# A change to a kernel

A Trainium2 kernel in Tile. Each change is traced through the code before it is run; then its result is given, and at the end why.

## The inputs

From the reference program:

~~~python
D_MODEL = 1024
BATCH = 1
SEQ = 512
DEPTH = 2
GRID_W = 64
CTX_LEN = 256
N_MIXERS = 2
N_CONV_LAYERS = (DEPTH + N_MIXERS - 1) // N_MIXERS
N_ATTN_LAYERS = DEPTH // N_MIXERS
HEAD_DIM = 128
N_HEADS = D_MODEL // HEAD_DIM
N_KV_HEADS = N_HEADS // 4
GQA_GROUP = N_HEADS // N_KV_HEADS
QKV_DIM = (N_HEADS + 2 * N_KV_HEADS) * HEAD_DIM
ROPE_THETA = 10000.0
ROPE_FREQS = HEAD_DIM // 4
Q_BLOCK = 128
D_FF = 2816
CONV_WIDTH = 3
N_SUBLAYERS = 3
N_MOD = 3
NORM_EPS = 1e-6
MACARON_WEIGHT = 0.5
kernel_name = "hybrid_conv_gqa_macaron_dit"
_drawn_inputs = setup_inputs
def setup_inputs(seed: int = 0) -> dict:
    key = jax.random.key(seed)
    ks = jax.random.split(key, 20)
    d, f = D_MODEL, D_FF
    nrm = jax.random.normal
    return {
        "x": nrm(ks[0], (BATCH, SEQ, d), jnp.float32),
        "c": nrm(ks[1], (BATCH, d), jnp.float32),
        "ctx": nrm(ks[2], (BATCH, CTX_LEN, d), jnp.float32),
        "c_ctx": nrm(ks[3], (d,), jnp.float32),
        "ada_w": nrm(ks[4], (DEPTH, d, N_SUBLAYERS * N_MOD * d), jnp.float32) * (0.5 * d ** -0.5),
        "ada_b": nrm(ks[5], (DEPTH, N_SUBLAYERS * N_MOD * d), jnp.float32) * 0.02,
        "norm_g": 1.0 + 0.02 * nrm(ks[6], (DEPTH, N_SUBLAYERS, d), jnp.float32),
        "final_g": 1.0 + 0.02 * nrm(ks[7], (d,), jnp.float32),
        "ffn_w_in": nrm(ks[8], (DEPTH, 2, d, 2 * f), jnp.float32) * d ** -0.5,
        "ffn_w_out": nrm(ks[9], (DEPTH, 2, f, d), jnp.float32) * f ** -0.5,
        "conv_w_in": nrm(ks[10], (N_CONV_LAYERS, d, 3 * d), jnp.float32) * d ** -0.5,
        "conv_w": nrm(ks[11], (N_CONV_LAYERS, CONV_WIDTH, d), jnp.float32) * CONV_WIDTH ** -0.5,
        "conv_w_out": nrm(ks[12], (N_CONV_LAYERS, d, d), jnp.float32) * d ** -0.5,
        "attn_w_qkv": nrm(ks[13], (N_ATTN_LAYERS, d, QKV_DIM), jnp.float32) * d ** -0.5,
        "attn_q_g": 1.0 + 0.02 * nrm(ks[14], (N_ATTN_LAYERS, HEAD_DIM), jnp.float32),
        "attn_k_g": 1.0 + 0.02 * nrm(ks[15], (N_ATTN_LAYERS, HEAD_DIM), jnp.float32),
        "attn_w_o": nrm(ks[16], (N_ATTN_LAYERS, N_HEADS * HEAD_DIM, d), jnp.float32) * (N_HEADS * HEAD_DIM) ** -0.5,
    }
def setup_inputs(seed=0):
    import zlib
    import numpy as np
    out = dict(_drawn_inputs(seed))
    spreads = {}
    factors = {'ctx': 5.278, 'norm_g': 4.064, 'final_g': 2.861, 'attn_q_g': 8.0, 'attn_k_g': 8.0}
    for name, (base, spread) in spreads.items():
        noise = np.random.default_rng([zlib.crc32(name.encode()), seed]).standard_normal(out[name].shape)
        drawn = base * np.exp(spread * noise) if base else spread * noise
        out[name] = __import__('jax').numpy.asarray(drawn.astype(out[name].dtype))
    for name, factor in factors.items():
        out[name] = (out[name] * factor).astype(out[name].dtype)
    return out
~~~

## The kernel

This version passes the check below. Parts that the changes do not touch are left out, as marked.

~~~python
import numpy as np
from contextlib import ExitStack, contextmanager
from types import SimpleNamespace
import concourse.bass as bass
import concourse.tile as tile
from concourse import mybir
from concourse._compat import with_exitstack
from concourse.masks import make_identity
F32 = mybir.dt.float32
F32R = mybir.dt.float32r
BF16 = mybir.dt.bfloat16
AF = mybir.ActivationFunctionType
ALU = mybir.AluOpType
AX = mybir.AxisListType
PSUM = bass.MemoryType.PSUM
P = 128
D = 1024
KC = D // P
F = 2816
FC = F // P
NL = 512
NX = 256
NT = NL + NX
NH = NT // 2
HEADS = 8
KVH = 2
HD = 128
EPS = 1e-6
GRID_W = 64
# ... lines 30 to 36 stand in the diff
LAT, CTX = 0, 1
BOTH = ((0, NL), (NL, NX))
HALVES = ((0, NL // 2), (NL // 2, NL // 2))
TOKENS = ((0, NH), (NH, NH))
ORDERED = {mybir.EngineType.PE, mybir.EngineType.SP}
CHAIN_ORDERED = {mybir.EngineType.DVE}
BOOT_ORDERED = {mybir.EngineType.DVE, mybir.EngineType.Activation}
VECTORS = (("cvec", 2 * KC), ("ada_b", 18 * KC), ("norm_g", 6 * KC), ("final_g", KC), ("conv_w", 3 * KC), ("attn_q_g", 2), ("attn_k_g", 2))
LN_EXP = "natural_log_exp_and_others"
RAWS = 5
GD_TAGS = ("g1", "g2", "c22")
GRANULES = 8
AHEAD = 3
WO_EARLY = 2
PRODUCTS = {"M1": ("A11", "B11", "A"), "M2": ("A12", "B21", "B"), "M3": ("S4", "B22", "C"), "M4": ("A22", "T4", "A"),
            "M5": ("S1", "T1", "C"), "M6": ("S2", "T2", "A"), "M7": ("S3", "T3", "A")}
T_SLOTS = {"B11": (0, 1), "B21": (2, 3), "B12": (4, 5), "T4": (4, 5), "T1": (6, 7), "B22": (8, 9), "T2": (10, 11), "T3": (12, 13)}
F_SLOTS = {(0, 0): 12, (1, 0): 13, (0, 1): 10, (1, 1): 11}
HELD_AFTER_T = ((6, 7), (10, 11), (8, 9))
LAST_T_SLOTS = {"B11": (0, 1), "B21": (2, 3), "B12": (6, 7), "T4": (6, 7), "T1": (8, 13), "B22": (9, 10), "T2": (11, 12), "T3": (4, 5)}
LAST_F_SLOTS = {(0, 0): 4, (1, 0): 5, (0, 1): 11, (1, 1): 12}
HELD_AFTER_LAST_T = ((8, 13), (11, 12), (9, 10))
HELD_AFTER_HEADS = ((6, 7), (9, 10))
def segments(off, n):
    out = []
    if off < NL:
        out.append((LAT, off, min(off + n, NL) - off))
    if off + n > NL:
        out.append((CTX, max(off, NL), off + n - max(off, NL)))
    return out
def product_order(count, parts, direct, boot=False):
    ends = {}
    at = 0
    for pi, n in enumerate(parts):
        at += n
        ends[at - 1] = pi
    order = []
    def done(c):
        if c in ends:
            order.append((ends[c], "out"))
    if boot:
        order += [(c, half + k) for half, k in ("00", "01", "10") for c in range(direct)]
        order += [(c, "11") for c in range(direct)]
    else:
        order += [(c, h + k) for h in "01" for c in range(2) for k in "01"]
        for c in range(2, direct):
            order += [(c, "10"), (c, "00"), (c, "11"), (c, "01")]
    order += [(direct, m) for m in ("M1", "M2")]
    for c in range(direct):
        done(c)
    order += [(direct, m) for m in ("M5", "M6")]
    for c in range(direct + 1, count):
        order += [(c, "M1"), (c, "M2"), (c - 1, "M7"), (c, "M5"), (c, "M6"), (c - 1, "M4")]
        if c == count - 1:
            order.append((c, "M7"))
        order.append((c - 1, "M3"))
        done(c - 1)
    order += [(count - 1, "M4"), (count - 1, "M3")]
    done(count - 1)
    return order
@with_exitstack
def backbone(ctx: ExitStack, tc: tile.TileContext, a: dict, out: bass.AP):
# ... lines 99 to 101 left out
    xp = ctx.enter_context(tc.tile_pool(name="xp", bufs=1))
    tmp = ctx.enter_context(tc.tile_pool(name="tmp", bufs=4))
    wp = ctx.enter_context(tc.tile_pool(name="wp", bufs=3))
# ... lines 105 to 108 left out
    def psum(**tags):
        with ExitStack() as st:
            for tag, n in tags.items():
# ... lines 112 to 120 left out
    vec, at = {}, 0
# ... lines 122 to 142 left out
    bias = ctile("bias", [P, BOOT_DIRECT, 2, 2])
    def slot(n, shape, name, dt=F32R):
# ... lines 145 to 165 left out
                t = wp.tile([P, D], F32, name=f"raw{n}", tag="raw", bufs=RAWS)[:, : u * k * P]
# ... lines 167 to 189 left out
    def place(n, where, k):
# ... lines 191 to 194 left out
        elif where[0] == "home":
            return [t[:, : k * P].rearrange("p (k c) -> p k c", c=P) for t in homes[where[1]]()]
        else:
            key, pair, j = where
            if key + str(pair) not in held_tiles:
                held_tiles[key + str(pair)] = [slot(s, [3, D // 2], f"{key}{s}") for s in pair]
            return [t[:, j, : k * P].rearrange("p (k c) -> p k c", c=P) for t in held_tiles[key + str(pair)]]
        return [t[:, z, : k * P].rearrange("p (k c) -> p k c", c=P) for z in range(2)]
    def w_fill(most=1 << 30):
        end = state["next"] + most
        while state["next"] < min(len(stream), end):
# ... lines 206 to 240 left out
    def add_plain(raw, u, ks, where=None, event=None, pinned=False):
# ... lines 242 to 251 left out
    def add_out(w, k0, npart, held=None, key="", events=(None, None), home=lambda m: None, pinned=lambda m: False):
        for m in range(0, KC, 2):
            n = raw_add(w[:, m : m + 2, k0 : k0 + npart, :], (2, npart), 2)
            for u in range(2):
                mm = m + u
                if held and mm // 3 < len(held):
                    add_plain(n, u, slice(0, npart), (key, held[mm // 3], mm % 3), events[mm // 3], pinned(mm))
                else:
                    add_plain(n, u, slice(0, npart), home(mm), None, pinned(mm))
    def add_products(key, sources, order, parts, direct, out_w, held, home=lambda c, kh: None, between=None):
        raw = {}
        seen = set()
        def need(c, which):
            if (c, which) not in raw:
                raw[c, which] = raw_add(sources[c][which], (1, KC), 2 if c < direct else 1)
        for c, which in ((0, 0), (0, 1), (1, 0), (1, 1)):
            need(c, which)
        for c, m in order:
            if m == "out":
                last = c == len(parts) - 1
                outs = out_w(c)
                add_out(*outs, held=held if last else None, key=f"{key}held", events=((key, "M5"), (key, "M6"), (key, "M3")))
                continue
            for which in range(2):
                need(c, which)
            if (c, m) == (0, "10") and between:
                between()
            if c >= direct:
                add_product(raw[c, 0], raw[c, 1], m)
            elif (c, m[1]) not in seen:
                seen.add((c, m[1]))
                k0 = 4 * int(m[1])
                for which in range(2):
                    where = home(c, int(m[1]))
                    add_plain(raw[c, which], 0, slice(k0, k0 + 4), where and ("home", (*where, which)))
    def add_product(g, u, m):
        def quad(q):
            return raw_tiles[g if q < 2 else u][0][:, 0, slice(4 * (q % 2), 4 * (q % 2) + 4)]
        def sub(o, x, y):
            dve.tensor_tensor(out=quad(o), in0=quad(x), in1=quad(y), op=ALU.subtract)
        def make(dh, dl):
            if m == "M1":
                split(dh, dl, quad(0))
            elif m == "M2":
                split(dh, dl, quad(1))
            elif m == "M5":
                sub(0, 0, 2)
                dve.tensor_tensor(out=quad(2), in0=quad(2), in1=quad(3), op=ALU.add)
                split(dh, dl, quad(2))
            elif m == "M6":
                sub(2, 3, 0)
                split(dh, dl, quad(2))
            elif m == "M7":
                split(dh, dl, quad(0))
            elif m == "M4":
                split(dh, dl, quad(3))
            else:
                sub(1, 1, 2)
                split(dh, dl, quad(1))
# ... lines 311 to 317 stand in the diff
        conv_pairs += [((j, 0), (j, 1)), ((j + 1, 0), (j + 1, 1)), ((j, 2), (j + 1, 2))]
    def starts(parts):
        out = [0]
        for n in parts:
            out.append(out[-1] + n)
        return out
    boot_raws = {}
# ... lines 325 to 335 stand in the diff
        ffn_products(0, 0, lambda c, kh: ("late", c) if kh and c < 2 else None, gate_raws)
        sources = [[a["conv_w_in"][j][:, u] for j, u in pair] for pair in conv_pairs]
        add_products("c01", sources, conv_order, (6, 6), CONV_DIRECT, lambda p: (a["conv_w_out"], 4 * p, 4), HELD_AFTER_T)
        ffn_products(0, 2)
        ffn_products(1, 0)
        add_units(a["attn_w_qkv"][0], lambda u, k0: ("slot", 12 + u, 4) if k0 else None, ("f10", "M7"))
        for t in range(1, 5):
            add_units(a["attn_w_qkv"][t])
        n = [raw_add(a["attn_w_qkv"][5][:, u : u + 1], (1, KC), 2) for u in range(2)]
        for q in range(4):
            add_plain(n[q // 2], 0, slice(4 * (q % 2), 4 * (q % 2) + 4))
        early = range(4, 4 + WO_EARLY)
        add_out(a["attn_w_o"], 0, 4, home=lambda m: ("home", ("wo", m - 4)) if m in early else None, pinned=lambda m: m >= 2)
        add_out(a["attn_w_o"], 4, 4, HELD_AFTER_HEADS, "oheld", ("head5", "head7"), pinned=lambda m: m < 6)
        ffn_products(1, 2)
    w_list()
    silu_c = ctile("silu_c", [P, KC, 2])
    ada_tasks = []
    ada_done = set()
    boot_tiles = {}
    def ada_setup(bp):
        act.activation(silu_c, cvec, AF.Sigmoid)
        dve.tensor_mul(silu_c, silu_c, cvec)
        wide = boot_tiles["silu"] = bp.tile([P, KC, 32], F32, name="silu_p", tag="silu_p")
        dve.memset(wide, 0.0)
        dve.tensor_copy(wide[:, :, :2], silu_c)
        ident = boot_tiles["ident"] = bp.tile([P, P], F32, name="identb", tag="identb")
        make_identity(nc, ident)
        boot_tiles["sums"] = bp.tile([P, 4, 2], F32, name="ads", tag="ads")
    def ada_put(i, hm, src_ps, vs):
        ks = slice(4 * (hm % 2), 4 * (hm % 2) + 4)
        to = slice(vs.start, vs.stop)
        bias = ada_b[:, i, hm // 2, ks].unsqueeze(2).to_broadcast((P, 4, len(vs)))
        dve.tensor_tensor(out=mods[i][:, hm // 2, ks, to], in0=src_ps[:, :, to], in1=bias, op=ALU.add)
    def ada_load(i, hm, places):
# ... lines 371 to 377 left out
    def ada_direct(i, hm, loaded, tag, turned="S"):
# ... lines 379 to 392 left out
        sums = boot_tiles["sums"]
        dve.tensor_reduce(out=sums, in_=pt.rearrange("p j (g c) -> p j c g", g=4)[:, :, :2, :], axis=AX.X, op=ALU.add)
        ada_put(i, hm, sums, range(2))
# ... lines 396 to 423 left out
    def ada_list():
        tasks = [(i, hm) for i in range(2) for hm in range(18) if i or hm > 5]
        at = 0
        for key, end in ADA_BY.items():
            steps = []
            for kh in range(2):
                steps += [lambda kh=kh: silu_load(kh)] + [rest] * 3
                for t in range(at, end):
# ... lines 432 to 436 left out
            at = end
    def bg_start(key, pool, order, direct, total):
        first, last = 10 if key == "c01" else 12, 7 * (total - 2 - direct) - 1
        n = room = 0
        for c, m in order:
            if m == "out":
                room += KC * OUT_SHARE * (first <= n < last)
            elif c >= direct:
                n += 1
                room += first <= n <= last
        pace.update(n=0, done=0, first=first, room=room, used=0, steps=sum(t < ADA_BY.get(key, 30) for t, _ in ada_tasks))
        ahead.update(pool=pool, depth={"c01": 2, "f00": 4}.get(key, 5), limit=KC * ADA_BY.get(key, 30), start=ahead.get("limit", 0))
# ... lines 449 to 583 left out
    def opening(i, s):
        rs = {}
        def rstd(grp, parts):
            rs[grp] = norm_rstd(grp, *parts)
# ... lines 588 to 627 left out
        def sums(which, p):
            if which == "T1":
                minus(full[0, 0], full[0, 1], full[0, 0], p)
            elif which == "T2":
                minus(full[0, 0], full[1, 1], full[0, 0], p)
            elif which == "T3":
                if p == 0:
                    full["T3"] = gp.tile([P, 4, geo.half], F32, name="fT3", tag="G1")
                minus(full["T3"], full[1, 1], full[0, 1], p)
            else:
                if p == 0:
                    full["T4"] = gp.tile([P, 4, geo.half], F32, name="fT4", tag="G3")
                minus(full["T4"], full[1, 0], full[0, 0], p)
        def sum_parted(which, p):
# ... lines 642 to 651 left out
        def parts(tok):
            rs["parts", tok] = norm_parts(geo.tokens[tok])
        def root(tok):
            rstd(geo.tokens[tok], rs["parts", tok])
        def root_sum(tok):
            rs["sum", tok] = root_of(*rs["parts", tok], geo.tokens[tok][1])
# ... lines 658 to 666 left out
        return dict(rs=rs, evict=evict, start=start, early=early, shift_columns=shift_columns, squares=squares, square=square, square_sum=square_sum, fill=w_fill, parts=parts, root=root, root_sum=root_sum, root_rest=root_rest, normed=normed, modulated=modulated, parted=parted, sums=sums, sum_parted=sum_parted)
    def mm3(ps, wh, wl, xh, xl, first, last, **kw):
        pe.matmul(ps, wh, xh, start=first, stop=False, **kw)
        pe.matmul(ps, wh, xl, start=False, stop=False, **kw)
        pe.matmul(ps, wl, xh, start=False, stop=last, **kw)
# ... lines 672 to 688 left out
    def project(grp, units, ps, interleave=False, mid=None, hooks={}):
        off, n = grp
        up = list(zip(units, ps))
        order = [(k, q) for k in range(KC) for q in up] if interleave else [(k, q) for q in up for k in range(KC)]
        for q, (k, (unit, p)) in enumerate(order):
            hook = hooks.get(q, mid if 2 * q == len(order) else None)
# ... lines 695 to 705 left out
    def out_steps(groups, passes, gh, gl, npart, after, alloc, width, scarce=0):
# ... lines 707 to 721 left out
        held = []
        major = width == 3
        for m0 in range(0, KC, width):
            ms = range(m0, min(m0 + width, KC))
            units = [w_ahead(scarce) if scarce else w_get() for _ in ms]
            if after:
                run(passes[0], ms, units, major)
                held.append((ms, units))
                for m in ms:
                    sq_add(m, passes[0])
# ... lines 732 to 743 left out
        if after:
            in_order()
            steps = iter(after(passes[0], norm_parts(passes[0])))
            flat = [(m, u) for ms, units in held for m, u in zip(ms, units)]
            n2 = 1 if width == 3 else 2
            behind = PASS_STEPS[n2]
            for j in range(0, KC, n2):
                ms, units = zip(*flat[j : j + n2])
                run(passes[1], ms, units, False)
                for what, n in behind.get(j, ()):
# ... lines 754 to 758 left out
                    else:
                        for m in n:
                            sq_add(m, passes[1])
# ... lines 762 to 765 left out
            pending.extend(after(passes[1], norm_parts(passes[1])))
# ... lines 767 to 770 left out
    def out_close(gh, gl, npart, op, narrow=False):
# ... lines 772 to 784 left out
        held = []
        for m0 in range(0, KC, 3):
# ... lines 787 to 789 left out
            held += zip(ms, units)
# ... lines 791 to 795 left out
        op["parts"](0)
# ... lines 797 to 799 left out
                  5: [("modulated", 1, 0, 1), ("parted", 1, 0, 0, "lo"), ("parted", 1, 0, 1, "hi"), ("squares", 1, [4])], 6: [("parted", 1, 0, 1, "lo"), ("squares", 1, [5])], 7: [("squares", 1, [6])]}
        if narrow:
            behind = NARROW
        for m, unit in held:
            run(two, [m], [unit])
            for name, *args in behind.get(m, ()):
                op[name](*args)
        w_done()
        held_tiles.clear()
    NARROW = {0: [("squares", 1, [0])], 1: [("root", 0), ("square", 1, 1), ("normed", 0, 0, 0), ("modulated", 0, 0, 0, "odd")],
              2: [("parted", 0, 0, 0, "hi"), ("normed", 0, 0, 1), ("modulated", 0, 0, 1, "odd"), ("parted", 0, 0, 0, "lo"), ("square_sum", 1, 1)],
              3: [("parted", 0, 0, 1, "hi"), ("normed", 1, 0, 0), ("modulated", 1, 0, 0, "odd"), ("parted", 0, 0, 1, "lo"), ("square", 1, 2)],
              4: [("parted", 1, 0, 0, "hi"), ("normed", 1, 0, 1), ("modulated", 1, 0, 1, "odd"), ("square_sum", 1, 2), ("parted", 1, 0, 0, "lo"), ("square", 1, 3)],
              5: [("parted", 1, 0, 1, "hi"), ("square_sum", 1, 3), ("square", 1, 4), ("parted", 1, 0, 1, "lo"), ("square", 1, 5)],
              6: [("square_sum", 1, 4), ("square", 1, 6), ("square_sum", 1, 5)], 7: [("square", 1, 7), ("square_sum", 1, 6), ("square_sum", 1, 7), ("parts", 1)]}
    LAST_OPENING = {(0, 0): [("fill", 2)], (2, 1): [("root", 1), ("normed", 0, 1, 0), ("modulated", 0, 1, 0, "odd"), ("parted", 0, 1, 0, "hi"), ("normed", 0, 1, 1)],
                    (2, 2): [("modulated", 0, 1, 1, "odd"), ("parted", 0, 1, 0, "lo"), ("parted", 0, 1, 1, "hi"), ("normed", 1, 1, 0)],
                    (2, 3): [("modulated", 1, 1, 0, "odd"), ("parted", 0, 1, 1, "lo"), ("parted", 1, 1, 0, "hi"), ("normed", 1, 1, 1)],
                    (3, 0): [("modulated", 1, 1, 1, "odd"), ("parted", 1, 1, 0, "lo"), ("parted", 1, 1, 1, "hi")]}
    OPENING = {(0, 0): [("squares", 1, [7])], (0, 2): [("parts", 1)], (2, 0): [("root", 1)],
               (2, 1): [("normed", 0, 1, 0), ("modulated", 0, 1, 0, "short"), ("parted", 0, 1, 0, "hi"), ("normed", 0, 1, 1)],
               (2, 2): [("modulated", 0, 1, 1, "short"), ("parted", 0, 1, 0, "lo"), ("parted", 0, 1, 1, "hi"), ("normed", 1, 1, 0)],
               (2, 3): [("modulated", 1, 1, 0, "short"), ("parted", 0, 1, 1, "lo"), ("parted", 1, 1, 0, "hi"), ("normed", 1, 1, 1)],
               (3, 0): [("modulated", 1, 1, 1, "short"), ("parted", 1, 1, 0, "lo"), ("parted", 1, 1, 1, "hi")],
               (3, 1): [("parted", 1, 1, 1, "lo")], (4, 1): [("evict",)], (4, 2): [("sums", "T1", 0)], (4, 3): [("sums", "T1", 1)], (5, 0): [("sum_parted", "T1", 0)],
               (5, 1): [("sum_parted", "T1", 1)], (5, 3): [("sums", "T2", 0)], (6, 0): [("sums", "T2", 1)], (6, 2): [("sums", "T3", 0), ("sums", "T3", 1)]}
    def opening_hooks(op, count, last=False):
        def do(items):
            def go():
                for name, *args in items:
                    op[name](*args)
            return go
        items = OPENING
        if last:
            items = {at: what for at, what in OPENING.items() if at not in ((0, 0), (0, 2), (2, 0), (6, 2))} | LAST_OPENING
# ... lines 835 to 840 stand in the diff
            hooks[8] = do([("sums", "T3", 0), ("sums", "T3", 1)] * last + [("sum_parted", "T2", 0), ("sum_parted", "T2", 1)])
            hooks[10] = do([("sums", "T4", 0), ("sums", "T4", 1), ("sum_parted", "T3", 0), ("sum_parted", "T3", 1), ("sum_parted", "T4", 0), ("sum_parted", "T4", 1)])
        return hooks
    def out_phase(*args):
        for _ in out_steps(*args):
            pass
    def gated(gp, count, width, per, tags):
        got = []
        for z in "hl":
            chunks = []
            for f in range(0, count, per):
                t = gp.tile([P, per, width], F32R, name=f"g{z}{f}", tag=tags(z, f // per))
                chunks += [t[:, q, :] for q in range(per)]
            got.append(chunks)
        return got
    behind_outs = []
    def products(gp, key, order, parts, direct, chunk, straight, out_args, after, passes, hooks, hold):
        live = {}
        at = starts(parts)
        total = at[-1]
        pairs = [0]
        bg_start(key, stage["aw"], order, direct, total)
        def directly(n, c, m):
            half, kh = int(m[0]), int(m[1])
            st = live.setdefault(c, {"taken": {}, "used": {}})
            if kh not in st["taken"]:
                mark = len(taken)
                st[kh] = [w_get(0) for _ in range(2)]
                st["taken"][kh] = taken[mark:]
                del taken[mark:]
            if kh == 0:
                st["ps", half] = [ptile(t, (P, T[f"B1{half + 1}"][0].shape[-1])) for t in ("BS" if pairs[0] == 3 and key != "f00" else "AC")]
                pairs[0] += 1
            xh, xl = T[f"B{kh + 1}{half + 1}"]
            for k in range(4):
                for (wh, wl), ps in zip(st[kh], st["ps", half]):
                    mm3(ps, wh[:, k, :], wl[:, k, :], xh[:, k, :], xl[:, k, :], kh == 0 and k == 0, kh == 1 and k == 3)
                if (n, k) in hooks:
                    hooks[n, k]()
                if k == 2 and half and (key != "f00" or n in (9, 10)):
# ... lines 881 to 885 left out
            if kh == 1:
                evictions.append(lambda ps=st["ps", half]: straight(c, half, ps))
                if n not in hold:
                    evict()
        def product(c, m, scarce):
# ... lines 891 to 901 left out
            if c == total - 1:
                traced.add((key, m))
# ... lines 904 to 911 left out
            elif m == "M6":
                st["g2"] = qp.tile([P, geo.half], F32, name="g2", tag="g2", bufs=2)
                act.activation(st["g2"], ps, AF.Copy)
                chunk(c, "c11", st)
            elif m == "M7":
                dve.tensor_tensor(out=st["c22"], in0=ps, in1=st["c22"], op=ALU.add)
                chunk(c, "c22", st)
            elif m == "M4":
                chunk(c, "c21", st)
            else:
                dve.tensor_tensor(out=st["g2"], in0=ps, in1=st["g2"], op=ALU.add)
                chunk(c, "c12", st)
                live.pop(c)
        steps = [n for n, (c, m) in enumerate(order) if m != "out" and c < direct]
        scarce = AHEAD if key == "f12" else 0
        for n, (c, m) in enumerate(order):
            if (c, m) == (1, "out"):
                scarce = 0
            if m == "out":
                last = c == len(parts) - 1
                if last and isinstance(after, dict):
                    out_close(*out_args(c), after)
                elif last and after == "end":
                    out_last(*out_args(c), gp)
                else:
                    out_phase(geo.groups, passes, *out_args(c), after if last else None, out_banks, 3, scarce)
                    if n in hooks:
                        hooks[n]()
                    for go in behind_outs:
                        go()
                    behind_outs.clear()
            elif c < direct:
                directly(n, c, m)
            else:
                product(c, m, scarce)
                bg()
            if n in hooks and m != "out":
                hooks[n]()
            if n == (steps[-1] + 2 if key == "f00" else steps[-1]):
                free_order()
    def ffn(gp, i, s, after, passes, hooks, boot=None):
        st_g, came = {}, {}
        parts = FFN_PARTS
# ... lines 955 to 961 stand in the diff
                st_g[p] = gated(gp, parts[p], 2 * geo.half, 2, lambda z, q: f"G{'hl'.index(z) * 2 + q}")
            return [x[f - at[p]] for x in st_g[p]]
        def chunk(f, what, st):
            if what == "c11":
                act.activation(st["g1"], st["g1"], AF.Silu)
            elif what == "c21":
                g1 = st["g1"]
                dve.tensor_mul(g1, g1, st["A"])
                gh, gl = g_of(f)
                split(gh[:, : geo.half], gl[:, : geo.half], g1)
            elif what == "c12":
                g2 = st["g2"]
                sig = act.activation(g2, g2, AF.Silu)
                if f == FC - 1:
                    tc.keep_in_program_order(sig)
                dve.tensor_mul(g2, g2, st["c22"])
                gh, gl = g_of(f)
                split(gh[:, geo.half :], gl[:, geo.half :], g2)
        def normed_late(f, ps):
            came[f] = [qp.tile([P, geo.half], F32, name="gd", tag=GD_TAGS[f], bufs=2) for _ in range(2)]
            for t, p in zip(came[f], reversed(ps)):
                dve.tensor_mul(t, p, boot["rs"][geo.tokens[0]])
                yield
        def shifted_late(f, ps):
            (up, t), (c0, c1) = came.pop(f), (bias[:, f, z, :] for z in range(2))
            for c, p in zip((c0, c1), ps):
                dve.tensor_copy(c, p[:, geo.half :])
            yield
            act.activation(t, t, AF.Silu, bias=c0[:, LAT : LAT + 1])
            yield
            dve.scalar_tensor_tensor(out=t, in0=up, scalar=c1[:, LAT : LAT + 1], in1=t, op0=ALU.add, op1=ALU.mult)
            yield
            yield from g_parts(f, 0, t)
        def g_parts(f, half, t):
            off, n = geo.tokens[half]
            def go():
                gh, gl = g_of(f)
                act.activation(gh[:, off : off + n], t, AF.Copy)
                yield
                dve.tensor_tensor(out=gl[:, off : off + n], in0=t, in1=gh[:, off : off + n].bitcast(F32), op=ALU.subtract)
            if f < 2:
                yield from go()
            else:
                behind_outs.append(lambda: list(go()))
        def straight(f, half, ps):
            if f == half == 0:
                gates.append(lambda: gate_vec(i, s, True))
            if boot and not half:
                yield from normed_late(f, ps)
                return
            if boot:
                yield from shifted_late(f, ps)
            tag = GD_TAGS[f] if boot else "c22" if f == 2 else f"g{1 + half}"
            t = qp.tile([P, geo.half], F32, name="gd", tag=tag, bufs=2)
            act.activation(t, ps[0][:, : geo.half], AF.Silu)
            yield
            dve.tensor_mul(t, t, ps[1][:, : geo.half])
            yield
            yield from g_parts(f, half, t)
# ... lines 1021 to 1027 stand in the diff
            p = j // 4
            if p not in st_z:
                st_z[p] = gated(gp, 4, NT, 2, lambda z, q: f"G{'hl'.index(z) * 2 + q}")
            return [x[j % 4] for x in st_z[p]]
        LATP, CTXP = 1, NL + 3
        def u_at(off):
            return LATP + off if off < NL else CTXP + off - NL
        def mixed(j, off, n):
            u, q = us[j], u_at(off)
            y = tmp.tile([P, NL], F32, name="cy", tag="t")[:, :n]
            act.activation(y, u[:, q - 1 : q - 1 + n], AF.Copy, scale=conv_k[:, 0, j : j + 1])
            dve.scalar_tensor_tensor(out=y, in0=u[:, q : q + n], scalar=conv_k[:, 1, j : j + 1], in1=y, op0=ALU.mult, op1=ALU.add)
            dve.scalar_tensor_tensor(out=y, in0=u[:, q + 1 : q + 1 + n], scalar=conv_k[:, 2, j : j + 1], in1=y, op0=ALU.mult, op1=ALU.add)
            return y
        def gate_out(j, half, b):
            off, n = TOKENS[half]
            zh, zl = z_of(j)
            for v, o, w in segments(off, n):
                y = mixed(j, o, w)
                dve.tensor_mul(y, y, b[:, o - off : o - off + w])
                split(zh[:, o : o + w], zl[:, o : o + w], y)
        def chunk(c, what, st):
            jj, kind = divmod(c, 3)
            j = 2 * jj + (kind if kind < 2 else 0)
            if kind < 2:
                if what == "c21":
                    u = u_new(j)
                    dve.tensor_mul(u[:, LATP : LATP + NH], st["g1"], st["A"])
                elif what == "c12":
                    for v, o, w in segments(*TOKENS[1]):
                        dve.tensor_mul(us[j][:, u_at(o) : u_at(o) + w], st["g2"][:, o - NH : o - NH + w], st["c22"][:, o - NH : o - NH + w])
            elif what == "c22":
                gate_out(j, 0, st["g1"])
            elif what == "c21":
                gate_out(j + 1, 0, st["A"])
# ... lines 1063 to 1070 left out
        def straight(c, half, ps):
# ... lines 1072 to 1085 left out
        def out_args(p):
            zh, zl = st_z.pop(p)
            return zh, zl, 4
        with tc.tile_pool(name="conv", bufs=1) as cp:
            products(gp, "c01", conv_order, (6, 6), CONV_DIRECT, chunk, straight, out_args, after, passes, hooks, (1, 3))
    def attention(gp, i, s):
        isq = HD ** -0.5
        kh, kl = ([gp.tile([P, NT], F32R, name=f"k{z}{g}", tag=f"k{z}{g}") for g in range(KVH)] for z in "hl")
        vh, vl = ([gp.tile([P, 6, HD], F32R, name=f"v{z}{g}", tag=f"v{z}{g}") for g in range(KVH)] for z in "hl")
        rq = gp.tile([P, 4, HEADS], F32, name="rq", tag="rq")
        nrq = gp.tile([P, 4, HEADS], F32, name="nrq", tag="nrq")
        qf = []
        ident = gp.tile([P, P], F32, name="ident", tag="ident")
        make_identity(nc, ident)
        wo_homes = [gp.tile([P, 2, D // 2], F32R, name=f"wo{q}", tag=f"wo{q}") for q in range(WO_EARLY)]
        for q, t in enumerate(wo_homes):
            homes["wo", q] = lambda t=t: [t[:, 0, :], t[:, 1, :]]
        with tc.tile_pool(name="rope", bufs=1) as rp, psum(Q=1, B=2, A=4, S=1):
# ... lines 1104 to 1114 left out
            def k_head(p, u, grp):
# ... lines 1116 to 1118 left out
                parts = parts_of(t, n, HD)
# ... lines 1120 to 1124 left out
                def post():
                    r = tmp.tile([P, NL], F32, name="hr", tag="t")[:, :n]
                    rstd_of(*parts, n, HD, r)
# ... lines 1128 to 1141 left out
            def behind(n):
# ... lines 1143 to 1146 left out
                hooks = {2: post} if waiting else {}
                if n:
                    begin()
                    hooks |= {7: post} if n == 1 else {3: begin, 6: post}
                return hooks
            def q_project(h, n, tag="A"):
# ... lines 1153 to 1158 left out
                project(lat, unit, [p], hooks=behind(n))
                w_done()
                heads.append(lambda: q_head(p, h))
            def k_project(grp, n):
                ps = banks(grp, 2, own=(grp is lat))
                project(grp, wk, ps, interleave=(grp is lat), hooks=behind(n))
# ... lines 1165 to 1215 left out
        with tc.tile_pool(name="core", bufs=2) as cp, psum(O=1, T=2, C=2), ExitStack() as more:
# ... lines 1217 to 1300 left out
    def out_last(gh, gl, npart, gp):
        one, two = geo.tokens
        held, roots = [], {}
        ones = gp.tile([P, P], F32, name="ones", tag="ones")
        eps = gp.tile([P, two[1]], F32, name="epsw", tag="epsw")
# ... lines 1306 to 1324 left out
        for m in range(KC):
            unit = w_get()
            held.append(unit)
# ... lines 1328 to 1333 left out
        parts = norm_parts(one)
        sums = ptile("S")[:, : two[1]]
        def add(t, first=False, last=False):
            pe.matmul(sums, ones, t, start=first, stop=last)
        def square(m):
# ... lines 1339 to 1343 left out
            else:
                t = gp.tile([P, two[1]], F32, name="sq", tag="sq", bufs=2)
# ... lines 1346 to 1351 left out
        for m, unit in enumerate(held):
# ... lines 1353 to 1356 left out
            if m == 2:
                root = ptile("A")[:, : one[1]]
                for t in parts:
                    pe.matmul(root, ones_r, t, start=(t is parts[0]), stop=(t is parts[1]))
# ... lines 1361 to 1365 left out
            elif m == 6:
                add(eps, first=True)
                last = sq
            else:
                add(ssq[0][:, two[0] : two[0] + two[1]])
                add(last)
                add(sq, last=True)
# ... lines 1373 to 1378 left out
        rsqrt(roots[two], sums, P, two[1], D)
# ... lines 1380 to 1385 left out
    def then(i, s, layout):
        def go(grp, parts):
# ... lines 1388 to 1392 left out
            return [lambda: rs.append(norm_rstd(grp, *parts))] + norm_steps(i, s, grp, rs, layout)
        return go
    with tc.tile_pool(name="apool", bufs=1) as apool, tc.tile_pool(name="g0", bufs=1) as gp, tc.tile_pool(name="qp", bufs=1) as qp, psum(A=3, B=1, C=3, S=1):
# ... lines 1396 to 1409 left out
        def aw_pool():
            with tc.tile_pool(name="aw", bufs=1) as stage["aw"]:
                yield
        with tc.tile_pool(name="boot", bufs=1) as bp, aw_pool():
# ... lines 1414 to 1417 left out
            raw_homes[5] = lambda: gp.tile([P, D], F32, name="raw5", tag="G0")
            late = {}
            def late_tile(tag, q):
                if tag not in late:
                    late[tag] = gp.tile([P, 3, D // 2], F32R, name=f"late{tag}", tag=tag)
# ... lines 1423 to 1450 left out
            def do(*items):
                def go():
                    for name, *args in items:
                        own[name](*args) if name in own else op[name](*args)
                return go
# ... lines 1456 to 1459 left out
                   "gate0": lambda n: run(gate0, n), "gate1": lambda n: run(gate1, n), "fill": w_fill, "raws": raw_fill, "put": scale_put}
            hooks = {(0, 0): do(("fill", 2)), (0, 1): do(("squares", 0, range(4))), (0, 2): do(("fill", 2)), (0, 3): do(("scale1", 1)),
                     (1, 0): do(("squares", 0, range(4, 8)), ("fill", 2)), (1, 1): do(("scale1", 1)), (1, 2): do(("scale1", 1)), (1, 3): do(("put",)),
                     (2, 0): do(("early", 1)), (2, 1): do(("parts", 0)), (2, 2): do(("fill", 2)), (2, 3): do(("fill", 2)),
                     (3, 0): do(("root", 0)), (3, 1): do(("squares", 1, range(KC))), (3, 3): do(("parts", 1)),
                     (4, 1): do(("shift0", 1)), (4, 2): do(("shift0", 1)), (4, 3): do(("shift0", 1), ("evict",), ("root_sum", 1), ("shift0", 1), ("root_rest", 1)),
                     (5, 0): do(("normed", 0, 1, 0), ("modulated", 0, 1, 0, "short"), ("normed", 0, 1, 1), ("parted", 0, 1, 0, "hi", 2), ("shift_columns", 0), ("parted", 0, 1, 0, "lo")),
                     (5, 1): do(("shift1", 1)), (5, 2): do(("shift1", 1)),
                     (5, 3): do(("shift1", 1), ("modulated", 0, 1, 1, "short"), ("normed", 1, 1, 0), ("parted", 0, 1, 1), ("normed", 1, 1, 1)),
                     (6, 0): do(("shift1", 1), ("evict",), ("modulated", 1, 1, 0), ("parted", 1, 1, 0, "both", 2), ("shift_columns", 1)),
                     (6, 1): do(("modulated", 1, 1, 1), ("normed", 0, 0, 0), ("parted", 1, 1, 1)),
                     (6, 2): do(("gate0", 1), ("modulated", 0, 0, 0), ("normed", 0, 0, 1), ("parted", 0, 0, 0)), (6, 3): do(("gate0", 1)),
                     (7, 0): do(("gate0", 1), ("raws",), ("modulated", 0, 0, 1), ("normed", 1, 0, 0), ("parted", 0, 0, 1)),
                     (7, 1): do(("modulated", 1, 0, 0), ("normed", 1, 0, 1), ("sums", "T1", 0), ("parted", 1, 0, 0)),
                     (7, 3): do(("gate0", 1), ("modulated", 1, 0, 1), ("sums", "T1", 1), ("parted", 1, 0, 1)),
                     (8, 0): do(("sum_parted", "T1", 0), ("sum_parted", "T1", 1), ("sums", "T2", 0), ("sums", "T2", 1)), (8, 2): do(("gate1", 1)), (8, 3): do(("gate1", 1)), (9, 0): do(("gate1", 1), ("raws",)), (9, 1): do(("gate1", 1)),
                     (11, 0): do(("fill", 2), ("sums", "T3", 0), ("sums", "T3", 1)), (11, 2): do(("fill", 2), ("sum_parted", "T2", 0), ("sum_parted", "T2", 1)),
                     14: do(("sums", "T4", 0), ("sums", "T4", 1), ("sum_parted", "T3", 0), ("sum_parted", "T3", 1), ("sum_parted", "T4", 0), ("sum_parted", "T4", 1))}
            op1 = opening(0, 1)
            ffn(gp, 0, 0, op1, TOKENS, hooks, op)
        op2 = opening(0, 2)
        with aw_pool():
            conv(gp, 0, 1, op2, TOKENS, opening_hooks(op1, 12))
        op3 = opening(1, 0)
        with aw_pool():
            ffn(gp, 0, 2, op3, TOKENS, opening_hooks(op2, 8))
        with aw_pool():
            ffn(gp, 1, 0, then(1, 1, "full"), BOTH, opening_hooks(op3, 8))
        assert not ada_tasks
    with tc.tile_pool(name="g1", bufs=1) as gp:
        stage["ssq"] = lambda: gp.tile([P, NT], F32, name="ssq", tag="ssq")
        heads = attention(gp, 1, 1)
    geo.__dict__.update(tokens=HALVES, half=NL // 2, groups=((0, NL),), t_slots=LAST_T_SLOTS, f_slots=LAST_F_SLOTS)
    op4 = opening(1, 2)
    with tc.tile_pool(name="g2", bufs=1) as gp, tc.tile_pool(name="qp2", bufs=1) as qp, psum(S=1, B=1, A=3, C=3):
# ... lines 1495 to 1501 stand in the diff
    col = (t % GRID_W).astype(np.float32)
    inv = (np.float32(ROPE_THETA) ** (-np.arange(NF, dtype=np.float32) / np.float32(NF))).astype(np.float32)
    c = np.empty((P, NL), np.float32)
    s = np.empty((P, NL), np.float32)
    for ax, pos in enumerate((row, col)):
        ang = inv[:, None] * pos[None, :]
        for half in range(2):
            sl = slice(64 * half + 32 * ax, 64 * half + 32 * ax + 32)
            c[sl] = np.cos(ang)
            s[sl] = np.sin(ang) if half else -np.sin(ang)
    return c, s
def _layout(i):
    def arr(name):
        return np.asarray(i[name])
    def vec(v):
        return v.reshape(*v.shape[:-1], KC, P)
    o = {}
    xt = np.concatenate([arr("x")[0], arr("ctx")[0]], axis=0).T
    o["x"] = xt.reshape(KC, P, NT)
    o["cvec"] = np.stack([vec(arr("c")[0]).T, vec(arr("c_ctx")).T], axis=-1)
    w = arr("ada_w").reshape(2, KC, P, 18, 512)
    o["ada_w"] = w[:1, :, :, :6].transpose(0, 3, 2, 1, 4)
    w = arr("ada_w").reshape(2, 2, 512, 18, 4, P).transpose(0, 3, 1, 4, 5, 2).reshape(36, 2, 4, P, 512)
    o["ada_t"] = w[6:]
    o["crow"] = np.stack([arr("c")[0].reshape(2, 512), arr("c_ctx").reshape(2, 512)], axis=1)
    o["ada_b"] = arr("ada_b").reshape(2, 9, KC, P).transpose(3, 0, 1, 2)
    o["norm_g"] = vec(arr("norm_g")).transpose(3, 0, 1, 2)
    o["final_g"] = vec(arr("final_g")).T
    o["ffn_w_in"] = arr("ffn_w_in").reshape(4, KC, P, 2, FC, P).transpose(0, 4, 2, 3, 1, 5)
    o["ffn_w_out"] = arr("ffn_w_out").reshape(4, FC, P, KC, P).transpose(0, 2, 3, 1, 4)
    w = arr("conv_w_in")[0].reshape(KC, P, 3, KC, P).transpose(3, 1, 2, 0, 4)
    o["conv_w_in"] = w[:, :, [1, 2, 0]]
    o["conv_w"] = vec(arr("conv_w")[0]).transpose(2, 0, 1)
    o["conv_w_out"] = arr("conv_w_out")[0].reshape(KC, P, KC, P).transpose(1, 2, 0, 3)
    w = arr("attn_w_qkv")[0].reshape(KC, P, 6, 2, P)
# ... lines 1537 to 1545 left out
    return {k: np.ascontiguousarray(v, dtype=np.float32) for k, v in o.items()}
def kernel(**inputs):
# ... lines 1548 to 1552 left out
    for name, v in _layout(inputs).items():
# ... lines 1554 to 1561 left out
~~~

## The check

Each version is built for the chip and then run in the instruction-level simulator with its race detector on. The run must end, and the outputs must be finite and agree with the reference within bounds. A version can fail by a data race, a semaphore race, a deadlock, NaN or inf, wrong values, a read of memory that it has not written, or a refusal by the build. The simulator fills memory that was never written with NaN and refuses most reads of bytes that still belong to an earlier tile. Tile gives a tile its slot at its first write; tiles of one tag take their slots in the order in which the code first writes them, while other ready work may be reordered; a deadlock over slots is found when the kernel is built.

## Change 1, to the kernel above

~~~diff
--- before.py
+++ after.py
@@ -30,7 +30,7 @@
 ROPE_THETA = 10000.0
 NF = HD // 4
 FFN_PARTS = (2, 4, 4, 4, 4, 4)
-FFN_DIRECT, CONV_DIRECT, BOOT_DIRECT = 2, 3, 3
+FFN_DIRECT, CONV_DIRECT, BOOT_DIRECT = {"f00": 3, "f02": 2, "f10": 2, "f12": 3}, 3, 3
 ADA_BY = {"f00": 10, "c01": 12, "f02": 19, "f10": 30}
 OUT_SHARE = 4
 CONV_PARTS = (4, 4)
@@ -311,7 +311,7 @@
                 raw_used(g)
                 raw_used(u)
         stream.append((None, None, 4, make))
-    ffn_order = {boot: product_order(FC, FFN_PARTS, BOOT_DIRECT if boot else FFN_DIRECT, boot) for boot in (False, True)}
+    ffn_order = {key: product_order(FC, FFN_PARTS, direct, key == "f00") for key, direct in FFN_DIRECT.items()}
     conv_order = product_order(12, (6, 6), CONV_DIRECT)
     conv_pairs = []
     for j in range(0, KC, 2):
@@ -325,11 +325,11 @@
     def w_list():
         def ffn_products(i, s, home=lambda c, kh: None, between=None):
             b = 2 * i + s // 2
-            boot = (i, s) == (0, 0)
+            key = f"f{i}{s}"
             held = {(1, 0): HELD_AFTER_T[:2], (1, 2): HELD_AFTER_LAST_T}.get((i, s), HELD_AFTER_T)
             sources = [[a["ffn_w_in"][b, f][:, z] for z in range(2)] for f in range(FC)]
             f0 = starts(FFN_PARTS)
-            add_products(f"f{i}{s}", sources, ffn_order[boot], FFN_PARTS, BOOT_DIRECT if boot else FFN_DIRECT, lambda p: (a["ffn_w_out"][b], f0[p], FFN_PARTS[p]), held, home, between)
+            add_products(key, sources, ffn_order[key], FFN_PARTS, FFN_DIRECT[key], lambda p: (a["ffn_w_out"][b], f0[p], FFN_PARTS[p]), held, home, between)
         def gate_raws():
             for hm in (4, 5):
                 boot_raws[hm] = [raw_add(a["ada_w"][0, hm, :, k : k + 2, :].rearrange("p k (j c) -> p k j c", c=P), (2, 4), 2) for k in range(0, KC, 2)]
@@ -835,6 +835,8 @@
         hooks = {at: do(what) for at, what in items.items()}
         if count > 8:
             hooks[7, 0], hooks[7, 2] = do([("sum_parted", "T2", 0)]), do([("sum_parted", "T2", 1)])
+            if last:
+                hooks[7, 0], hooks[7, 2], hooks[7] = do([("sums", "T3", 0), ("sums", "T3", 1)]), do([("sum_parted", "T2", 0)]), do([("sum_parted", "T2", 1)])
             hooks[8, 0] = do([("sums", "T4", 0), ("sums", "T4", 1), ("sum_parted", "T3", 0), ("sum_parted", "T3", 1)])
             hooks[9, 1] = do([("sum_parted", "T4", 0), ("sum_parted", "T4", 1)])
         else:
@@ -955,7 +957,7 @@
         at = starts(parts)
         part = {f: p for p in range(len(parts)) for f in range(at[p], at[p + 1])}
         key = f"f{i}{s}"
-        order = ffn_order[bool(boot)]
+        order = ffn_order[key]
         def g_of(f):
             p = part[f]
             if p not in st_g:
@@ -1021,7 +1023,7 @@
         def out_args(p):
             gh, gl = st_g.pop(p)
             return gh, gl, parts[p]
-        products(gp, key, order, parts, BOOT_DIRECT if boot else FFN_DIRECT, chunk, straight, out_args, after, passes, hooks, (3, 4, 5) if boot else (1, 3))
+        products(gp, key, order, parts, FFN_DIRECT[key], chunk, straight, out_args, after, passes, hooks, (3, 4, 5) if boot else (1, 3))
     def conv(gp, i, s, after, passes, hooks):
         st_z, us = {}, {}
         def z_of(j):
@@ -1495,7 +1497,7 @@
         stage["ssq"] = lambda: gp.tile([P, NT], F32, name="ssq", tag="ssq")
         stage["aw"] = None
         out_close(*heads, 4, op4, True)
-        ffn(gp, 1, 2, "end", None, opening_hooks(op4, 8, True))
+        ffn(gp, 1, 2, "end", None, opening_hooks(op4, 12, True))
 def _rope_tables():
     t = np.arange(NL)
     row = (t // GRID_W).astype(np.float32)
~~~

### Trace

1. The diff, hunk by hunk.
 - `FFN_DIRECT` becomes a dict per key: f00 3, f02 2, f10 2, f12 3. Only f12 moves, from 2 to 3.
 - `ffn_order` is keyed by name; boot is `key == "f00"`.
 - `w_list`'s `ffn_products` uses the key, so f12's weight stream changes.
 - `opening_hooks` gains a `last` branch for `count > 8`: hooks `(7, 0)`, `(7, 2)` and `7`, touching fT3 (tag G1) and T2.
 - `ffn` looks up `ffn_order[key]`.
 - `products` receives `FFN_DIRECT[key]`.
 - The last call passes 12, moving the T2/T3/T4 work.

2. Keys. `ffn_products` is called with (0,0), (0,2), (1,0) and (1,2); `ffn` likewise. All four strings are in the dict. For f00, `product_order(22, FFN_PARTS, 3, True)` equals the old call, and `bias` still takes `BOOT_DIRECT` = 3. f02 and f10 keep 2. Producer and consumer both read `ffn_order[key]`, so unit order agrees by construction.

3. The new f12 order, run by hand with direct = 3, `ends` = {1:0, 5:1, 9:2, 13:3, 17:4, 21:5}.
 - n 0..7: (0,00) (0,01) (1,00) (1,01) (0,10) (0,11) (1,10) (1,11).
 - n 8..11: (2,10) (2,00) (2,11) (2,01).
 - n 12, 13: (3,M1) (3,M2); n 14: (0,out), since only c = 1 of 0..2 is in `ends`; n 15, 16: (3,M5) (3,M6).
 - The middle runs c = 4 to 21 as before; chunk 5 ends part 1. The end is (21,M4) (21,M3) (5,out).

4. Does the weight stream match `directly` for chunk 2? In `add_products`, (2,"10") first sees k = 0 and emits two units; (2,"00") is already seen; (2,"11") emits k = 1. In `directly`, n = 8 takes kh 0 through `w_get(0)`, n = 9 reuses `st[0]`, n = 10 takes kh 1 and n = 11 reuses it. Raws for chunk 2 are added with 2 uses, one per k. The counts agree. The release lies in left-out lines, but it has no f12 branch and conv drives the identical c = 2 sequence through it.

5. Are the new hooks reached? n = 7, 8 and 9 are direct steps, so `(7, 0)`, `(7, 2)`, `(8, 0)` and `(9, 1)` fire inside the k loop; `hooks[7]` fires after the step because m is "11". Under direct 2, n = 8 and 9 would have been products and those tuples would never fire; the order now has direct 3. The `else` hooks 8 and 10 are not installed, so nothing runs twice. The `last` filter drops (6, 2), so T3 is made once, at (7, 0).

6. Are source values destroyed early? LAST_F_SLOTS: full[0,0] 4, full[1,0] 5, full[0,1] 11, full[1,1] 12. LAST_T_SLOTS: T2 on (11,12), T3 on (4,5), T4 and B12 on (6,7), T1 on (8,13).
 - (4,2), (4,3): T1 = full[0,1] − full[0,0], stored in full[0,0]; parted at (5,0), (5,1) to 8 and 13.
 - (5,3), (6,0): T2 = full[1,1] − T1, in full[0,0], after T1's parting.
 - (7,0): both halves of `minus(full["T3"], full[1,1], full[0,1], p)` read slots 12 and 11.
 - (7,2) and 7: T2 is parted into 11 and 12, after those reads. Had T3 stayed behind, it would have read overwritten slots; the new `(7, 0)` line closes this.
 - (8,0): T4 = full[1,0] − full[0,0] reads 5 and 4, then `sum_parted` T3 takes 4 and 5. T2 was already parted from slot 4 at (7,2) and 7.
 - (9,1): T4 is parted to 6 and 7.

7. Does T4 overwrite B12 while it is still read? B12 is used at n = 4, 6 and 8. The (9,1) hook comes after n = 8 in the code, so the slot's next tile waits for that release; step 9 reads B11, so PE does not wait on T4. B11, B21 and B22 keep their own slots. First uses of the sums: T1 at n = 15, T2 at n = 16, and T3, T4 later. Each is written before use.

8. Could tags G1 and G3 cycle? fT3 (G1) is first written at (7,0), fT4 (G3) at (8,0). Part 0 of `gated` has 2 chunks with `per` 2, so only G0 and G2. Part 1 first writes G1 and G3 at chunk 4, after `sum_parted` T3 and T4 at (8,0) and (9,1). No cycle follows from these lines.

9. Chunk 2 now runs through `straight` and belongs to part 1. Could its g tile on G0 block part 0's output? `f < 2` is false, so `g_parts` appends to `behind_outs`. In `products` that list runs after `out_phase` for (0,out), at n = 14. So `g_of(2)` first writes G0 after part 0's reads are traced, and before any other chunk of part 1 uses its tile. Columns: half 1 is (256, 256), half 0 is (0, 256), in a tile 512 wide. Both halves are written before (1,out).

10. The temporary of chunk 2 has tag "c22", `bufs=2`: half 1 from n = 10 and half 0 from n = 11, both live until `behind_outs` at n = 14. Would chunk 3 want a third c22 first? The allocation in `product` is left out; only M7's use of `st["c22"]` is printed. The f00 path holds the same two c22 tiles over the same (3,M1), (3,M2), out sequence, with `GD_TAGS[2]` = "c22", through the same `product` code. The allocation therefore comes at or after M5, n = 15. Shape is [P, geo.half] in both uses, so no space grows.

11. PSUM pairs. n = 0, 2, 4 take A and C (three each), n = 6 takes B and S as pair 3, n = 8 and 9 take A and C again. n = 8 needs pair 0's banks and n = 9 pair 1's. Their evictions are held at n = 1 and 3 and released by `("evict",)` at (4,1), with further `evict()` calls at n = 5 and 7. M1 at n = 12 takes A; M2 at n = 13 takes B, evicted after n = 7. The pool is A=3, B=1, C=3, S=1, as conv has. The two closures bind their own `c` and `half`, since each `directly` call has its own. Tiles of different tags in these pools, which are open together, do not share a bank, so no collision arises between them; the Trainium skill states that collisions are per bank and quadrant.

12. `free_order` now comes at n = 11 instead of 7. In between, DVE in code order waits on PE n = 8 for T4's slot, then on n = 10 and 11 for chunk 2's banks. PE at n = 8 to 11 waits only on work traced earlier. No cycle. `bg_start` gets direct 3 with first = 12 and no ada tasks left, as `assert not ada_tasks` requires.

13. Numbers: three direct chunks replace one Winograd chunk by plain three-term products, which does not loosen accuracy. All new operations are existing calls on the same memories.

14. Weighing. No fault was found. The riskiest new access is T2 written over slots 11 and 12, which T3 still needs; the `hooks[7, 0]` line for `last` orders T3 first. Second is chunk 2's early g tile, closed by `behind_outs`. What remains uncertain is left-out weight-slot bookkeeping under `scarce`. The forecast is a pass.

Verdict before the run: it passes the check (chance of passing: 84 in 100).

### Result

The version passed the check. It also gave the right result on a Trainium2 chip.

## Why change 1 passed

A near version deadlocked:

~~~text
DeadlockException: Deadlock detected!
Tile raw273_20855 (needed by I-20856, InstDMACopy from kernel.py::173) is waiting for a slot of tag 'raw' of pool 'wp' (bufs=5); all of that tag's slots are held by raw268_20234, raw269_20245, raw270_20300, raw271_20584, raw272_20589.
Tile tT2h_20834 (needed by I-20836, InstActivation from kernel.py::147) is waiting for a slot of tag 'T11' of pool 'xp' (bufs=1); all of that tag's slots are held by f01_20657.
If the tiles on a line above must be live at the same time, raise bufs= for their tag or give some of them another tag.
  line 1559, in kernel: with _tile.TileContext(nc) as tc, tc.manual_schedule(engines=ORDERED):
~~~

From that version to this one:

~~~diff
--- before.py
+++ after.py
@@ -837,5 +837,5 @@
             hooks[7, 0], hooks[7, 2] = do([("sum_parted", "T2", 0)]), do([("sum_parted", "T2", 1)])
             if last:
-                hooks[7] = do([("sums", "T3", 0), ("sums", "T3", 1)])
+                hooks[7, 0], hooks[7, 2], hooks[7] = do([("sums", "T3", 0), ("sums", "T3", 1)]), do([("sum_parted", "T2", 0)]), do([("sum_parted", "T2", 1)])
             hooks[8, 0] = do([("sums", "T4", 0), ("sums", "T4", 1), ("sum_parted", "T3", 0), ("sum_parted", "T3", 1)])
             hooks[9, 1] = do([("sum_parted", "T4", 0), ("sum_parted", "T4", 1)])
~~~

The fragile place is the order of T3 against T2's split. `LAST_F_SLOTS` puts full[0,1] in slot 11 and full[1,1] in slot 12; `LAST_T_SLOTS` puts T2 in the same two slots. `minus(full["T3"], full[1,1], full[0,1], p)` is the last reader of both.

In this version `hooks[7, 0]` runs the two T3 sums, and only then do `hooks[7, 2]` and `hooks[7]` split T2. These hooks are installed because the last call now passes 12. Step 7 is direct with 2 direct chunks as well; the third direct chunk makes steps 8 to 11 direct, so that `(8, 0)` and `(9, 1)` fire too.

The near version kept `sum_parted` T2 at `(7, 0)` and `(7, 2)` and put T3's sums in `hooks[7]`, after them. Its message shows the result: tT2h, written by an InstActivation, waits for tag 'T11', held by f01_20657. That tile is full[0,1], whose remaining reader is T3's sum, traced later. Likely the DVE order (`BOOT_ORDERED`) keeps T3 behind T2's blocked low part, so f01 is never released. The raw273 line, with all five 'raw' slots held, is likely the same stall backing up into the weight stream.

The deciding rule, from the message and the build's slot handling: a tile waits until its slot's holder is released, and that release must not need work placed behind the wait.

The trace in hindsight. Step 6 decided it: it found that T3 must read slots 11 and 12 before T2 takes them, and named the `hooks[7, 0]` line. Its consequence is false: "Had T3 stayed behind, it would have read overwritten slots". The near version's build stopped with a slot deadlock, with tT2h waiting for T11, so nothing was overwritten.

Step 10 infers from the f00 path where `product` allocates c22, since those lines are left out; step 4 rests on left-out release lines, and step 14 left the `scarce` bookkeeping open. The pass settles these for this version's build and simulator run, and the separate correct chip run shows the result there.

The recounted steps (12 direct, `(0, "out")` at n = 14, `free_order` at n = 11) hold.

To carry over. When a change moves the hooks that build or split sums sharing slots with their sources, list each slot's last reader and check that it is traced before the first write of the slot's next tile; in Tile the reverse order here stopped the build with a slot deadlock.
